# A change to a kernel

A Trainium2 kernel in Tile for eight cores. Each change is traced through the code before it is run; then its result is given, and at the end why.

## The inputs

From the reference program:

~~~python
D_MODEL = 1024
BATCH = 1
SEQ = 2048
DEPTH = 1
MEM_LEN = 256
ATT_WIDTH = D_MODEL // 2
HEAD_DIM = 64
N_ATT_HEADS = ATT_WIDTH // HEAD_DIM
CONV_WIDTH = D_MODEL - ATT_WIDTH
CONV_K = 3
DILATED_PATTERNS = ((128, 1), (512, 4), (2048, 16))
N_MEM_HEADS = 4
MEM_HEAD_DIM = D_MODEL // N_MEM_HEADS
D_FF = 4 * D_MODEL
NORM_EPS = 1e-6
NEG_INF = -1e30
IN_COLS = 3 * ATT_WIDTH + 3 * CONV_WIDTH
kernel_name = "hybrid_dilated_attn_shortconv_block"
_drawn_inputs = setup_float32
def setup_float32(seed: int = 0) -> dict:
    key = jax.random.key(0)
    ks = jax.random.split(key, 17)
    f32 = jnp.float32
    def dense(k, fan_in, shape, gain=1.0):
        return jax.random.normal(k, shape, f32) * (gain * fan_in ** -0.5)
    def gain(k, n):
        return 1.0 + 0.02 * jax.random.normal(k, (n,), f32)
    return {
        "x": jax.random.normal(ks[0], (BATCH, SEQ, D_MODEL), f32),
        "mem": jax.random.normal(ks[1], (BATCH, MEM_LEN, D_MODEL), f32),
        "g_mix": gain(ks[2], D_MODEL),
        "w_in": dense(ks[3], D_MODEL, (D_MODEL, IN_COLS)),
        "conv_w": dense(ks[4], CONV_K, (CONV_K, CONV_WIDTH)),
        "g_attn_out": gain(ks[5], ATT_WIDTH),
        "g_conv_out": gain(ks[6], CONV_WIDTH),
        "w_out": dense(ks[7], D_MODEL, (D_MODEL, D_MODEL), 0.5),
        "g_xattn": gain(ks[8], D_MODEL),
        "g_mem": gain(ks[9], D_MODEL),
        "w_q_mem": dense(ks[10], D_MODEL, (D_MODEL, D_MODEL)),
        "w_kv_mem": dense(ks[11], D_MODEL, (D_MODEL, 2 * D_MODEL)),
        "w_o_mem": dense(ks[12], D_MODEL, (D_MODEL, D_MODEL), 0.5),
        "g_mlp": gain(ks[13], D_MODEL),
        "w_up": dense(ks[14], D_MODEL, (D_MODEL, D_FF)),
        "w_down": dense(ks[15], D_FF, (D_FF, D_MODEL), 0.5),
        "g_final": gain(ks[16], D_MODEL),
    }
def setup_float32(seed=0):
    import zlib
    import numpy as np
    out = dict(_drawn_inputs(seed))
    spreads = {}
    factors = {'g_mix': 3.424,
     'g_attn_out': 8.0,
     'g_conv_out': 8.0,
     'g_xattn': 8.0,
     'g_mem': 8.0,
     'g_mlp': 4.941,
     'g_final': 2.866}
    for name, (base, spread) in spreads.items():
        noise = np.random.default_rng([zlib.crc32(name.encode()), seed]).standard_normal(out[name].shape)
        drawn = base * np.exp(spread * noise) if base else spread * noise
        out[name] = __import__('jax').numpy.asarray(drawn.astype(out[name].dtype))
    for name, factor in factors.items():
        out[name] = (out[name] * factor).astype(out[name].dtype)
    return out
def setup_inputs():
    return {k: jnp.asarray(v).astype(jnp.bfloat16) for k, v in setup_float32(0).items()}
~~~

## The kernel

This version passes the check below.

~~~python
import concourse.bass as bass
from concourse import mybir
from concourse.libnrt import PhysicalAddress
from concourse.replica_groups import get_dma_mask_from_physical, logical_to_physical_core_id
bf = mybir.dt.bfloat16
f32 = mybir.dt.float32
hf = mybir.dt.float16
PRE = 1.0 / 16
LN16 = 2.772588722239781
LN8 = 2.0794415416798357
A = mybir.ActivationFunctionType
Op = mybir.AluOpType
AX = mybir.AxisListType
CORES = ("core_a", "core_b", "hbm")
GROUPS = [list(range(8))]
EPS = 1e-6
NEG = -1e30
BIG = 3e38
KB = 1024
def to_root(tc, cc, sems, dsts, srcs):
    for arm in tc.SwitchCoreId([mybir.EngineType.Pool], n=256):
        rank = arm.logical % 8
        root = arm.logical - rank
        total = 0
        for r in range(8):
            here = logical_to_physical_core_id(root + r, arm.node_id_4)
            there = logical_to_physical_core_id(root, arm.node_id_4)
            mask = get_dma_mask_from_physical(here, there)
            total += bin(mask).count("1")
            if r == rank:
                to = PhysicalAddress.from_phys(there)
                for sem, dst, src in zip(sems, dsts, srcs):
                    cc.remote_dma(dst[:, r, :], src, remote_sem=sem, pid=to.pnc, routing_id=to.rid,
                                  dma_engine_mask=mask)
        if rank == 0:
            for sem, dst in zip(sems, dsts):
                cc.wait_inc(sem, total, acquire=[dst])
def input_shard_spec():
    return {"x": (None, CORES, None), "w_kv_mem": (None, CORES)}
def kernel(tc, ins, outs):
    nc = tc.nc
    V, S, G = nc.vector, nc.scalar, nc.gpsimd
    with (
        tc.sbuf_pool(name="wp", bufs=1) as wp,
        tc.sbuf_pool(name="el", bufs=1) as el,
        tc.sbuf_pool(name="sb", bufs=1) as sb,
        tc.psum_pool(name="mm", bufs=4) as pm,
        tc.psum_pool(name="oo", bufs=2) as pa,
        tc.psum_pool(name="cv", bufs=2) as pc,
        tc.tile_pool(name="dr", bufs=1, space=bass.MemoryType.DRAM) as dr,
    ):
        def mmt(shape=(128, 512), dt=f32):
            return pm.tile(list(shape), dt, name="mm", tag="mm")
        def att(shape=(128, 512), dt=f32):
            return pa.tile(list(shape), dt, name="oo", tag="oo")
        def cvt(shape=(128, 512), dt=f32):
            return pc.tile(list(shape), dt, name="cv", tag="cv")
        def gate(dma, inst):
            tc.add_manual_dep(dma.ins, inst.ins.name,
                              mybir.DependencyInfo(mybir.DependencyClass.Sync, mybir.DependencyReason.DATA),
                              reason="pace")
        class Ordered:
            on = False
            def matmul(self, *a, **k):
                i = nc.tensor.matmul(*a, **k)
                return tc.keep_in_program_order(i) if self.on else i
            def transpose(self, *a, **k):
                i = nc.tensor.transpose(*a, **k)
                return tc.keep_in_program_order(i) if self.on else i
        T = Ordered()
        S.preload_act_table_set("natural_log_exp_and_others")
        xn = [el.tile([128, 1024], bf, name=f"xn{t}", offset=t * 2 * KB) for t in range(2)]
        gmx = sb.tile([8, 128], bf, name="gmx")
        gst = sb.tile([40, 128], bf, name="gst")
        ga = sb.tile([128, 4], bf, name="ga")
        nc.sync.dma_start(out=xn[0][:], in_=ins["x"][0, 0:128, :])
        nc.scalar.dma_start(out=gmx[:], in_=ins["g_mix"].rearrange("(a b) -> a b", b=128))
        nc.scalar.dma_start(out=xn[1][:], in_=ins["x"][0, 128:256, :])
        def load_win(g, deps=(None, None)):
            w = wp.tile([128, 8, 512], bf, name=f"win{g}", offset=g * 8 * KB)
            for h in range(2):
                d = nc.sync.dma_start(out=w[:, h * 4:(h + 1) * 4, :],
                                      in_=ins["w_in"].rearrange("(k p) n -> p k n", p=128)[:, h * 4:(h + 1) * 4, g * 512:(g + 1) * 512])
                if deps[h] is not None:
                    gate(d, deps[h])
            return w
        win = [load_win(0), load_win(1)]
        nc.sync.dma_start(out=gst[0:8, :], in_=ins["g_xattn"].rearrange("(a b) -> a b", b=128))
        nc.sync.dma_start(out=gst[8:16, :], in_=ins["g_mlp"].rearrange("(a b) -> a b", b=128))
        nc.sync.dma_start(out=gst[16:24, :], in_=ins["g_mem"].rearrange("(a b) -> a b", b=128))
        nc.sync.dma_start(out=gst[24:28, :], in_=ins["g_conv_out"].rearrange("(a b) -> a b", b=128))
        nc.sync.dma_start(out=gst[28:40, :], in_=ins["conv_w"].rearrange("t (a b) -> (t a) b", b=128))
        nc.sync.dma_start(out=ga[:], in_=ins["g_attn_out"].rearrange("(m c) -> m c", c=4))
        win.append(load_win(2))
        mn = [el.tile([128, 1024], bf, name=f"mn{t}", offset=(4 + t * 2) * KB) for t in range(2)]
        wkv = wp.tile([128, 8, 256], bf, name="wkv", offset=20 * KB)
        ident = sb.tile([128, 128], bf, name="ident")
        G.memset(ident[:], 0.0)
        G.affine_select(out=ident[:], in_=ident[:], pattern=[[-1, 128]], compare_op=Op.not_equal,
                        fill=1.0, base=0, channel_multiplier=1)
        ones = sb.tile([128, 128], bf, name="ones")
        V.memset(ones[:], 1.0)
        wrm = sb.tile([128, 512], bf, name="wrm")
        V.memset(wrm[:], 0.0)
        epsc = sb.tile([128, 1], f32, name="epsc")
        V.memset(epsc[:], EPS)
        ln16 = sb.tile([128, 3], f32, name="ln16")
        V.memset(ln16[:, 0:1], LN16)
        V.memset(ln16[:, 1:2], LN16 - LN8)
        V.memset(ln16[:, 2:3], 2 * LN16)
        identh = sb.tile([128, 128], hf, name="identh")
        V.tensor_copy(identh[:], ident[:])
        warm = mmt()
        for _ in range(9):
            T.matmul(warm[:], ones[:], wrm[:], start=True, stop=True)
        mb = sb.tile([128, 256], f32, name="mb")
        G.memset(mb[:], 0.0)
        G.affine_select(out=mb[:, 0:128], in_=mb[:, 0:128], pattern=[[1, 128]],
                        compare_op=Op.is_ge, fill=NEG, base=0, channel_multiplier=-1)
        G.affine_select(out=mb[:, 128:256], in_=mb[:, 128:256], pattern=[[-1, 128]],
                        compare_op=Op.is_ge, fill=NEG, base=0, channel_multiplier=1)
        mb3 = sb.tile([128, 4, 128], bf, name="mb3")
        G.memset(mb3[:], 0.0)
        G.affine_select(out=mb3[:], in_=mb3[:], pattern=[[0, 4], [-1, 128]],
                        compare_op=Op.is_ge, fill=NEG, base=0, channel_multiplier=1)
        em = sb.tile([128, 2, 256], bf, name="em")
        G.memset(em[:], BIG)
        G.affine_select(out=em[:, :, 0:128], in_=em[:, :, 0:128], pattern=[[0, 2], [1, 128]],
                        compare_op=Op.is_ge, fill=0.0, base=0, channel_multiplier=-1)
        G.affine_select(out=em[:, :, 128:256], in_=em[:, :, 128:256], pattern=[[0, 2], [-1, 128]],
                        compare_op=Op.is_ge, fill=0.0, base=0, channel_multiplier=1)
        um = sb.tile([128, 4], bf, name="um")
        G.memset(um[:], 1.0)
        G.affine_select(out=um[:], in_=um[:], pattern=[[-32, 4]], compare_op=Op.is_ge, fill=0.0,
                        base=0, channel_multiplier=1)
        G.affine_select(out=um[:], in_=um[:], pattern=[[32, 4]], compare_op=Op.is_ge, fill=0.0,
                        base=31, channel_multiplier=-1)
        bm = sb.tile([128, 32], bf, name="bm")
        with nc.allow_low_precision("exact 0/1 sums"):
            V.tensor_reduce(out=bm[:], in_=ident[:].rearrange("p (u v) -> p v u", u=4), axis=AX.X, op=Op.add)
        hs = sb.tile([8, 128], hf, name="hs")
        G.memset(hs[:], 1.0)
        G.affine_select(out=hs[:], in_=hs[:], pattern=[[1, 128]], compare_op=Op.is_ge, fill=0.0,
                        base=0, channel_multiplier=-16)
        G.affine_select(out=hs[:], in_=hs[:], pattern=[[-1, 128]], compare_op=Op.is_ge, fill=0.0,
                        base=15, channel_multiplier=16)
        hsT = sb.tile([128, 8], bf, name="hsT")
        G.memset(hsT[:], 1.0)
        G.affine_select(out=hsT[:], in_=hsT[:], pattern=[[-16, 8]], compare_op=Op.is_ge, fill=0.0,
                        base=0, channel_multiplier=1)
        G.affine_select(out=hsT[:], in_=hsT[:], pattern=[[16, 8]], compare_op=Op.is_ge, fill=0.0,
                        base=15, channel_multiplier=-1)
        hm = sb.tile([128, 8, 2], f32, name="hm")
        V.memset(hm[:], 1.0)
        V.memset(hm[:, 0:1, :], 0.0)
        qa = wp.tile([128, 2048], hf, name="qa", offset=48 * KB)
        ka = wp.tile([128, 2048], hf, name="ka", offset=52 * KB)
        vT = wp.tile([64, 2048], hf, name="vT", offset=56 * KB)
        osr = wp.tile([65, 2048], hf, name="osr", offset=60 * KB)
        va = wp.tile([128, 3, 16, 65], hf, name="va", offset=112 * KB)
        kvall = wp.tile([128, 8, 2, 256], hf, name="kvall", offset=118 * KB + 256)
        R4 = qa[64:68, :].rearrange("p (n u j) -> p n u j", n=4, u=4)
        dg = sb.tile([128, 4, 128], hf, name="dg")
        V.memset(dg[64:68], 1.0)
        G.affine_select(out=dg[64:68], in_=dg[64:68], pattern=[[1, 4], [0, 128]], compare_op=Op.is_equal,
                        fill=0.0, base=0, channel_multiplier=-1)
        G.memset(qa[64:128, :], 0.0)
        V.memset(ka[64:128, :], 1.0)
        V.memset(va[:, :, :, 64:65], 1.0)
        gT = sb.tile([128, 48], f32, name="gT")
        tg = mmt((128, 1024), bf)
        T.transpose(tg[:, 0:8], gmx[:], ident[0:8, 0:8])
        V.tensor_scalar(gT[:, 0:8], tg[:, 0:8], PRE, None, op0=Op.mult)
        g_mix, g_xat, g_mlp, g_mem, g_cvo = (gT[:, 0:8], gT[:, 8:16], gT[:, 16:24], gT[:, 24:32], gT[:, 32:36])
        cw = gT[:, 36:48].rearrange("p (t c) -> p t c", t=3)
        def gb(g, a, b, n):
            return g[:, a:b].unsqueeze(2).to_broadcast([128, b - a, n])
        def bc(r, n):
            return r.unsqueeze(1).to_broadcast([r.shape[0], n, r.shape[1]])
        def rstd(name, sqt, nch, d, shape=256, pre=False, tag="rst"):
            ps = cvt()
            for k in range(nch):
                T.matmul(ps[:, 0:shape], ones[:], sqt[:, k, :], start=(k == 0), stop=(k == nch - 1))
            r = sb.tile([128, shape], f32, name=name, tag=tag, bufs=2 if tag == "rst" else 1)
            S.activation(r[:], ps[:, 0:shape], A.Ln, bias=epsc[:], scale=1.0 / d)
            if pre == 2:
                rq = sb.tile([128, shape], f32, name=name + "q")
                S.activation(rq[:], r[:], A.Exp, scale=-0.5, bias=ln16[:, 1:2])
                S.activation(r[:], r[:], A.Exp, scale=-0.5, bias=ln16[:, 0:1])
                return r, rq
            if pre:
                S.activation(r[:], r[:], A.Exp, scale=-0.5, bias=ln16[:, 0:1])
            else:
                S.activation(r[:], r[:], A.Exp, scale=-0.5)
            return r
        xg = sb.tile([128, 8, 258], hf, name="xg", tag="t1")
        sq = sb.tile([128, 8, 256], bf, name="sq", tag="t2")
        xT = sb.tile([128, 8, 256], bf, name="xT", tag="t4")
        tps = [cvt((128, 2, 256), bf), att((128, 2, 256), bf), cvt((128, 2, 256), bf), att((128, 2, 256), bf)]
        for j in range(4):
            for kk in range(2):
                for t in range(2):
                    k = 2 * j + kk
                    T.transpose(tps[j][:, kk, t * 128:(t + 1) * 128], xn[t][:, k * 128:(k + 1) * 128], ident[:])
            if j < 2:
                V.tensor_tensor(xg[:, 2 * j:2 * j + 2, 2:258], tps[j][:], gb(g_mix, 2 * j, 2 * j + 2, 256), op=Op.mult)
            else:
                for kk in range(2):
                    k = 2 * j + kk
                    S.activation(xg[:, k, 2:258], tps[j][:, kk, :], A.Copy, scale=g_mix[:, k:k + 1])
        for j in range(4):
            S.activation(sq[:, 2 * j:2 * j + 2, :], tps[j][:], A.Square)
            V.tensor_copy(xT[:, 2 * j:2 * j + 2, :], tps[j][:])
        hx = sb.tile([128, 8, 2], hf, name="hx")
        hall = sb.tile([128, 8, 8, 2], hf, name="hall")
        od = wp.tile([128, 4, 256], hf, name="od", offset=126 * KB + 256)
        dn = sb.tile([8, 256], hf, name="dn")
        col1 = tc.collective(replica_groups=GROUPS, shared_outs=[hall[:], qa[0:64, :], ka[0:64, :], vT[:], kvall[:], od[:], dn[:]], sems=6)
        cc = col1.__enter__()
        q1 = qa[:].rearrange("d (n p) -> d n p", n=16)
        k1 = ka[:].rearrange("d (n p) -> d n p", n=16)
        v1 = vT[:].rearrange("d (n p) -> d n p", n=16)
        q2 = qa[:].rearrange("d (n p r) -> d r n p", n=4, r=4)
        k2 = ka[:].rearrange("d (n p r) -> d r n p", n=4, r=4)
        v2 = vT[:].rearrange("d (n p r) -> d r n p", n=4, r=4)
        q3 = qa[:].rearrange("d (p r) -> d r p", r=16)
        k3 = ka[:].rearrange("d (p r) -> d r p", r=16)
        v3 = vT[:].rearrange("d (p r) -> d r p", r=16)
        emf = em[:].rearrange("p a b -> p (a b)")
        mx3 = sb.tile([128, 16], f32, name="mx3")
        nmx3 = sb.tile([128, 16], hf, name="nmx3")
        def widemax(t):
            ps = att((128, 4, 128))
            T.matmul(ps[:], ident[:], mb3[:], start=True, stop=False)
            for i in range(4):
                r = 4 * t + i
                T.matmul(ps[:, i, :], q3[:, r, :], k3[:, r, :], start=False, stop=(i == 3))
            tc.keep_in_program_order(V.tensor_reduce(out=mx3[:, 4 * t:4 * t + 4], in_=ps[:], axis=AX.X, op=Op.max))
            if t == 3:
                V.tensor_scalar(nmx3[:], mx3[:], -1.0, None, op0=Op.mult)
        T.on = True
        dsts, pace = [qa, ka, vT], {}
        memT = sb.tile([128, 8, 256], hf, name="memT", tag="t5")
        msq = sb.tile([128, 8, 256], bf, name="msq", tag="t2")
        def mem_transposes():
            for j in range(4):
                tp = cvt((128, 2, 256), bf) if j % 2 else att((128, 2, 256), bf)
                for kk in range(2):
                    for t in range(2):
                        k = 2 * j + kk
                        T.transpose(tp[:, kk, t * 128:(t + 1) * 128], mn[t][:, k * 128:(k + 1) * 128], ident[:])
                V.tensor_tensor(memT[:, 2 * j:2 * j + 2, :], tp[:], gb(g_mem, 2 * j, 2 * j + 2, 256), op=Op.mult)
                S.activation(msq[:, 2 * j:2 * j + 2, :], tp[:], A.Square)
        pid = V.partition_id()
        r2e = sb.tile([128, 258], f32, name="r2e")
        V.tensor_copy(r2e[:, 0:2], hm[:, bass.ds(pid, 1), :].rearrange("p o t -> p (o t)"))
        for g in range(3):
            if g == 2:
                for i in range(2):
                    cc.wait_inc(cc.sems[i], inc, acquire=[dsts[i][:]])
                cc.wait_inc(cc.sems[3], inc, acquire=[hall[:]])
            sr = el.tile([128, 4, 256], hf, name=f"src{g}", offset=(8 + g * 2) * KB)
            ps = [mmt((128, 2, 256)) for _ in range(2)]
            for k in range(8):
                wv = win[g][:, k, :].rearrange("p (m c) -> p c m", c=4)
                for c in range(4):
                    pace[g, k] = T.matmul(ps[c // 2][:, c % 2, :], wv[:, c, :], xg[:, k, 2:258],
                             start=(k == 0 and c % 2 == 0), stop=(k == 7 and c % 2 == 1), skip_group_check=True)
                if g == 0 and k == 6:
                    r1, r1q = rstd("r1", sq, 8, 1024, pre=2, tag="r1")
                if g == 2 and k == 2:
                    rm = rstd("rm", msq, 8, 1024)
                if g == 2 and k == 3:
                    V.tensor_tensor(r2e[:, 2:258], r1[:], r1[:], op=Op.mult)
                    tc.keep_in_program_order(V.tensor_copy(
                        xg[:, :, 0:2], hall[:, bass.ds((pid + 7) % 8, 1), :, :].rearrange("p o k t -> p (o k) t")))
                if g == 2 and k > 3:
                    widemax(k - 4)
            for j in range(2):
                V.tensor_tensor(sr[:, 2 * j:2 * j + 2, :], ps[j][:], bc((r1q if g == 0 else r1)[:], 2), op=Op.mult)
            inc = cc.remote_dma_broadcast_einops(
                dsts[g][0:64, :].rearrange("p (r t) -> p r t", r=8), sr[:],
                remote_sem=cc.sems[g], rearrange="R (S j) c t -> S (c j) R t")
            if g == 0:
                tg2 = att((128, 1024), bf)
                T.transpose(tg2[:, 0:40], gst[:], ident[0:40, 0:40])
                V.tensor_copy(gT[:, 8:48], tg2[:, 0:40])
                V.tensor_scalar(gT[:, 8:24], gT[:, 8:24], PRE, None, op0=Op.mult)
                V.tensor_tensor(hx[:], xg[:, :, 256:258], bc(r1[:, 254:256], 8), op=Op.mult)
                cc.remote_dma_broadcast_einops(hall[:], hx[:], remote_sem=cc.sems[3], repeat="R p k t -> S p R k t")
                for t in range(2):
                    gate(nc.sync.dma_start(out=mn[t][:], in_=ins["mem"][0, t * 128:(t + 1) * 128, :]), pace[0, 7])
            if g == 1:
                mem_transposes()
        cc.wait_inc(cc.sems[2], inc, acquire=[vT[:]])
        w_cg = load_win(4, (pace[1, 3], pace[2, 2]))
        w_xc = load_win(5, (pace[2, 2], pace[2, 4]))
        W = {}
        def loads():
            w_bg = load_win(3, (pace["m"], pace["m"]))
            wout = wp.tile([128, 8, 1024], bf, name="wout", offset=64 * KB)
            gate(nc.sync.dma_start(out=wkv[:], in_=ins["w_kv_mem"].rearrange("(k p) n -> p k n", p=128)), pace["m"])
            gate(nc.sync.dma_start(out=wout[:, 4:8, :],
                                   in_=ins["w_out"][512:1024].rearrange("(c p) n -> p c n", p=128)), pace["m"])
            gate(nc.sync.dma_start(out=wout[:, 0:4, :],
                                   in_=ins["w_out"][0:512].rearrange("(m c) n -> m c n", c=4)), pace["m"])
            wqm = wp.tile([128, 8, 1024], bf, name="wqm", offset=80 * KB)
            wom = wp.tile([128, 8, 1024], bf, name="wom", offset=96 * KB)
            for w, nm_ in ((wqm, "w_q_mem"), (wom, "w_o_mem")):
                for h in range(4):
                    gate(nc.sync.dma_start(out=w[:, 2 * h:2 * h + 2, :],
                                           in_=ins[nm_].rearrange("(k p) n -> p k n", p=128)[:, 2 * h:2 * h + 2, :]), pace["m"])
            W.update(bg=w_bg, out=wout, qm=wqm, om=wom)
        idv = identh[:].rearrange("p (n u s) -> p n s u", n=4, s=8)
        o12 = wp.tile([65, 1536], f32, name="o12", offset=0)
        o3s = wp.tile([65, 512], f32, name="o3s", offset=6 * KB)
        def maxpass(n):
            mx = sb.tile([128, 8], f32, name="mx", tag="mx", bufs=2)
            jk = el.tile([128, 256], f32, name="mjk", offset=15 * KB)
            for g in range(4):
                ps = mmt((128, 2, 256))
                los = []
                for i in range(2):
                    if g < 2:
                        b = 4 * n + 2 * g + i
                        q, c, p = q1[:, b, :], k1[:, b, :], k1[:, b - 1:b + 1, :]
                        lone = b == 0
                    else:
                        r = 2 * (g - 2) + i
                        q, c, p = q2[:, r, n, :], k2[:, r, n, :], k2[:, r, n - 1:n + 1, :]
                        lone = n == 0
                    lo = 128 if lone else 0
                    los.append(lo)
                    pace["m"] = T.matmul(ps[:, i, lo:256], q, c if lone else p, start=True, stop=True)
                for i, lo in enumerate(los):
                    V.tensor_tensor_reduce(jk[:, lo:256], ps[:, i, lo:256], mb[:, lo:256], 1.0, NEG, Op.add, Op.max,
                                           mx[:, 2 * g + i:2 * g + i + 1])
                if g < 3:
                    yield
            nmx = sb.tile([128, 8], hf, name="nmx", tag="nmx", bufs=2)
            V.tensor_scalar(nmx[:], mx[:], -1.0, None, op0=Op.mult)
            am = sb.tile([128, 4, 4], hf, name="am", tag="am", bufs=2)
            V.tensor_tensor(am[:], nmx[:, 4:8].unsqueeze(2).to_broadcast([128, 4, 4]),
                            um[:].unsqueeze(1).to_broadcast([128, 4, 4]), op=Op.mult)
            yield
            pt = mmt()
            T.matmul(pt[64:68, 0:128], nmx[:, 0:4], identh[:], start=True, stop=True)
            for r in range(4):
                T.matmul(pt[64:68, 128:256].rearrange("p (v r) -> p r v", r=4)[:, r, :], am[:, r, :], bm[:],
                         start=True, stop=True)
            for e in range(8):
                T.matmul(pt[64:68, 256 + e * 16:256 + (e + 1) * 16], idv[:, n, e, :], nmx3[:], start=True, stop=True)
            nm = sb.tile([128, 128], hf, name="nm", tag="nm", bufs=2)
            V.tensor_reduce(out=nm[64:68, :], in_=pt[64:68, 0:384].rearrange("p (a j) -> p j a", a=3), axis=AX.X, op=Op.min)
            V.tensor_tensor(R4[:, n], dg[64:68], bc(nm[64:68, :], 4), op=Op.mult)
            yield
        def exps(ps, width):
            pT = el.tile([128, 512], bf, name="pT", tag="pT", bufs=8, offset=0)
            S.activation(pT[:, 0:width], ps[:, 0:width], A.Exp)
            return pT
        def masks(pT, w, pool):
            if pool:
                G.affine_select(out=pT[:, 0:w].rearrange("p (a b) -> p a b", b=128)[:, 0::2, :],
                                in_=pT[:, 0:w].rearrange("p (a b) -> p a b", b=128)[:, 0::2, :],
                                pattern=[[0, (w // 128 + 1) // 2], [1, 128]], compare_op=Op.is_ge, fill=0.0, base=0,
                                channel_multiplier=-1)
                G.affine_select(out=pT[:, 0:w].rearrange("p (a b) -> p a b", b=128)[:, 1::2, :],
                                in_=pT[:, 0:w].rearrange("p (a b) -> p a b", b=128)[:, 1::2, :],
                                pattern=[[0, w // 256], [-1, 128]], compare_op=Op.is_ge, fill=0.0, base=0,
                                channel_multiplier=1)
            else:
                V.tensor_tensor(pT[:, 0:w], pT[:, 0:w], emf[:, 0:w], op=Op.min)
        def triangle(pT, pool):
            v = pT[:].rearrange("p (a b) -> p a b", a=4)
            if pool:
                G.affine_select(out=v, in_=v, pattern=[[0, 4], [1, 128]], compare_op=Op.is_ge, fill=0.0, base=0,
                                channel_multiplier=-1)
            else:
                V.tensor_tensor(v, v, em[:, 0:1, 0:128].to_broadcast([128, 4, 128]), op=Op.min)
        pending = []
        def flush(keep):
            while len(pending) > keep:
                pending.pop(0)()
        def span(n):
            st = {}
            def pv(dst, lhsT, rhs, last=False):
                if not st:
                    st["o"] = att()
                T.matmul(dst(st["o"]), lhsT, rhs, start="first" not in st, stop=last, skip_group_check=True)
                st["first"] = 1
            b0 = 4 * n
            def at(lo, w):
                return lambda o: o[0:65, lo:lo + w]
            def at2(r):
                return lambda o: o[0:65, :].rearrange("d (p r) -> d r p", r=4)[:, r, :]
            psA = mmt()
            for i in range(2):
                T.matmul(psA[:, i * 256:(i + 1) * 256], k1[:, b0 + i, :], q1[:, b0 + i:b0 + i + 2, :], start=True, stop=True)
            pA = exps(psA, 512)
            masks(pA, 512, True)
            def pvA():
                for i in range(2):
                    pv(at(i * 128, 256), va[:, 0, b0 + i, :], pA[:, i * 256:(i + 1) * 256])
            pending.append(pvA)
            yield
            psB = mmt()
            T.matmul(psB[:, 0:256], k1[:, b0 + 2, :], q1[:, b0 + 2:b0 + 4, :], start=True, stop=True)
            T.matmul(psB[:, 256:384], k1[:, b0 + 3, :], q1[:, b0 + 3, :], start=True, stop=True)
            wB = 384
            if n:
                wB = 512
                T.matmul(psB[:, 384:512], k1[:, b0 - 1, :], q1[:, b0, :], start=True, stop=True)
            pB = exps(psB, wB)
            masks(pB, wB, False)
            def pvB():
                pv(at(256, 256), va[:, 0, b0 + 2, :], pB[:, 0:256])
                pv(at(384, 128), va[:, 0, b0 + 3, :], pB[:, 256:384])
                if n:
                    pv(at(0, 128), va[:, 0, b0 - 1, :], pB[:, 384:512])
            pending.append(pvB)
            yield
            def done():
                if n < 3:
                    S.activation(o12[:, n * 512:(n + 1) * 512], st["o"][0:65, :], A.Copy)
                else:
                    V.tensor_tensor(osr[:, 1536:2048], st["o"][0:65, :], o3s[:], op=Op.add)
            if n == 0:
                ps = mmt()
                for r in range(4):
                    T.matmul(ps[:, r * 128:(r + 1) * 128], k2[:, r, 0, :], q2[:, r, 0, :], start=True, stop=True)
                pT = exps(ps, 512)
                triangle(pT, True)
                def pvC():
                    for r in range(4):
                        pv(at2(r), va[:, 1, r, :], pT[:, r * 128:(r + 1) * 128], last=(r == 3))
                    done()
                pending.append(pvC)
                yield
            else:
                for h in range(2):
                    ps = mmt()
                    for i in range(2):
                        r = 2 * h + i
                        T.matmul(ps[:, i * 256:i * 256 + 128], k2[:, r, n, :], q2[:, r, n, :], start=True, stop=True)
                        T.matmul(ps[:, i * 256 + 128:i * 256 + 256], k2[:, r, n - 1, :], q2[:, r, n, :], start=True, stop=True)
                    pT = exps(ps, 512)
                    masks(pT, 512, h == 0)
                    def pvC(h=h, pT=pT):
                        for i in range(2):
                            r = 2 * h + i
                            pv(at2(r), va[:, 1, 4 * n + r, :], pT[:, i * 256:i * 256 + 128])
                            pv(at2(r), va[:, 1, 4 * n - 4 + r, :], pT[:, i * 256 + 128:i * 256 + 256], last=(r == 3))
                        if h == 1:
                            done()
                    pending.append(pvC)
                    yield
        def wide(t):
            ps = mmt()
            for i in range(4):
                r = 4 * t + i
                T.matmul(ps[:, i * 128:(i + 1) * 128], k3[:, r, :], q3[:, r, :], start=True, stop=True)
            pT = exps(ps, 512)
            triangle(pT, t % 2 == 1)
            def pvW():
                o3 = att((128, 4, 128))
                for i in range(4):
                    T.matmul(o3[0:65, i, :], va[:, 2, 4 * t + i, :], pT[:, i * 128:(i + 1) * 128], start=True, stop=True)
                S.activation(o3s[:].rearrange("d (p r) -> d r p", r=16)[:, 4 * t:4 * t + 4, :], o3[0:65, :, 96:128], A.Copy)
                V.tensor_tensor(osr[:].rearrange("d (p r) -> d r p", r=16)[:, 4 * t:4 * t + 4, 0:96], o3[0:65, :, 0:96],
                                o12[:].rearrange("d (p r) -> d r p", r=16)[:, 4 * t:4 * t + 4, 0:96], op=Op.add)
            pending.append(pvW)
        merged = sb.tile([128, 8, 256], hf, name="merged", tag="t3")
        cnv = el.tile([128, 4, 256], f32, name="cnv", offset=16 * KB)
        cgs = wp.tile([128, 4, 258], f32, name="cgs", offset=8 * KB)
        u = wp.tile([128, 4, 258], hf, name="u", offset=13 * KB)
        dgw = wp.tile([128, 4, 3, 128], bf, name="dgw", offset=16 * KB)
        for c in range(4):
            for tap in range(3):
                tc.keep_in_program_order(G.tensor_scalar(dgw[:, c, tap, :], ident[:], cw[:, tap, c:c + 1], None, op0=Op.mult))
        csq = sb.tile([128, 8, 256], bf, name="csq", tag="t2")
        def conv():
            for c in range(4):
                pcg = cvt()
                for k in range(8):
                    T.matmul(pcg[:, 0:258], w_cg[:, k, c * 128:(c + 1) * 128], xg[:, k, :], start=(k == 0), stop=(k == 7))
                    yield
                S.activation(cgs[:, c, :], pcg[:, 0:258], A.Copy)
            for c in range(4):
                pxc = cvt()
                for k in range(8):
                    T.matmul(pxc[:, 0:258], w_xc[:, k, c * 128:(c + 1) * 128], xg[:, k, :], start=(k == 0), stop=(k == 7))
                    yield
                V.tensor_tensor(cgs[:, c, :], pxc[:, 0:258], cgs[:, c, :], op=Op.mult)
                G.tensor_tensor(u[:, c, :], cgs[:, c, :], r2e[:], op=Op.mult)
            for c in range(4):
                pbg = cvt()
                for k in range(8):
                    T.matmul(pbg[:, 0:256], W["bg"][:, k, c * 128:(c + 1) * 128], xg[:, k, 2:258], start=(k == 0), stop=(k == 7))
                    yield
                for tap in range(3):
                    T.matmul(pbg[:, 256:512], dgw[:, c, tap, :], u[:, c, tap:tap + 256], start=(tap == 0), stop=(tap == 2))
                yield
                bgs = sb.tile([128, 256], f32, name="bgs", tag="ct", bufs=1)
                S.activation(bgs[:], pbg[:, 0:256], A.Copy)
                V.tensor_tensor(cnv[:, c, :], pbg[:, 256:512], bgs[:], op=Op.mult)
                (V if c == 3 else G).tensor_tensor(cnv[:, c, :], cnv[:, c, :], r1[:], op=Op.mult)
                S.activation(csq[:, c, :], cnv[:, c, :], A.Square)
        cgen = conv()
        def fill(x):
            for _ in range(x):
                next(cgen, None)
        def vparts():
            for p, vv in enumerate((v1, v2, v3)):
                tp = att((128, 16, 64), hf)
                for b in range(16):
                    src = vv[:, b, :] if p != 1 else vv[:, b % 4, b // 4, :]
                    T.transpose(tp[:, b, :], src, identh[0:64, 0:64])
                S.activation(va[:, p, :, 0:64], tp[:], A.Copy)
                yield
        vgen = vparts()
        M = [maxpass(n) for n in range(4)]
        for g in range(4):
            next(M[0])
            fill(5)
            if g == 1:
                loads()
        next(vgen)
        for g in range(4):
            next(M[1])
            if g == 1:
                next(M[0])
            else:
                next(vgen, None)
            fill(5)
        ws = list(range(4))
        for n in range(4):
            sp = span(n)
            for g in range(4):
                next(sp, None)
                flush(2)
                if n < 2:
                    next(M[n + 2])
                if (n == 2 and g == 3) or (n == 3 and g < 3):
                    wide(ws.pop(0))
                if n < 3 and g == 1:
                    next(M[n + 1])
                fill(4)
        flush(0)
        for _ in cgen:
            pass
        rc = rstd("rc", csq, 4, 512)
        for c in range(4):
            V.scalar_tensor_tensor(merged[:, 4 + c, :], cnv[:, c, :], g_cvo[:, c:c + 1], rc[:],
                                   op0=Op.mult, op1=Op.mult)
        i1 = cc.remote_dma_broadcast_einops(dn[:], osr[64:65, :], remote_sem=cc.sems[5],
                                            rearrange="R o (S t) -> S (R o) t")
        i2 = cc.remote_dma_broadcast_einops(od[:], osr[0:64, :], remote_sem=cc.sems[5],
                                            rearrange="R (c j) (S t) -> S (R j) c t", sizes=dict(c=4))
        cc.wait_inc(cc.sems[5], i1 + i2, acquire=[od[:], dn[:]])
        pkv = cvt((128, 2, 256))
        for a in range(2):
            for k in range(8):
                T.matmul(pkv[:, a, :], wkv[:, k, a * 128:(a + 1) * 128], memT[:, k, :], start=(k == 0), stop=(k == 7))
        kvs = sb.tile([128, 2, 256], hf, name="kvs")
        V.tensor_tensor(kvs[:], pkv[:], bc(rm[:], 2), op=Op.mult)
        inc = cc.remote_dma_broadcast_einops(kvall[:], kvs[:], remote_sem=cc.sems[4], repeat="R p a m -> S p R a m")
        cc.wait_inc(cc.sems[4], inc, acquire=[kvall[:]])
        col1.__exit__(None, None, None)
        pw = [mmt((128, 2, 256)) for _ in range(4)]
        def wout_conv(o):
            for c in range(4, 8):
                T.matmul(pw[o // 2][:, o % 2, :], W["out"][:, c, o * 128:(o + 1) * 128], merged[:, c, :],
                         start=(c == 4 and o % 2 == 0), stop=False, skip_group_check=True)
        odq = sb.tile([128, 8, 256], bf, name="odq", tag="t2")
        rdl = sb.tile([8, 256], f32, name="rdl")
        rds = sb.tile([8, 256], f32, name="rds")
        rdh = sb.tile([8, 256], hf, name="rdh")
        S.activation(rdl[:], dn[:], A.Ln)
        S.activation(odq[:, 0:2, :], od[:, 0:2, :], A.Square)
        V.tensor_tensor(odq[:, 2:4, :], od[:, 2:4, :], od[:, 2:4, :], op=Op.mult)
        S.activation(rds[:], rdl[:], A.Exp, scale=-2.0)
        S.activation(rdh[:], rdl[:], A.Exp, scale=-1.0)
        psh = cvt()
        for c in range(4):
            T.matmul(psh[0:8, 0:256], hsT[:], odq[:, c, :], start=(c == 0), stop=(c == 3))
        T.matmul(psh[:, 256:512], hs[:], rdh[:], start=True, stop=True)
        at_ = el.tile([128, 4, 256], hf, name="at_", offset=10 * KB)
        ssh = sb.tile([8, 256], bf, name="ssh")
        V.tensor_tensor(ssh[:], psh[0:8, 0:256], rds[:], op=Op.mult)
        for j in range(2):
            fin = V.tensor_tensor(at_[:, 2 * j:2 * j + 2, :], od[:, 2 * j:2 * j + 2, :], bc(psh[:, 256:512], 2), op=Op.mult)
        gaf = sb.tile([128, 4], f32, name="gaf")
        tc.keep_in_program_order(V.tensor_copy(gaf[:], ga[:]))
        wup = []
        for g in range(8):
            w = wp.tile([128, 8, 512], bf, name=f"wup{g}", offset=g * 8 * KB)
            for h in range(2):
                d = nc.sync.dma_start(out=w[:, 4 * h:4 * h + 4, :],
                                  in_=ins["w_up"].rearrange("(k p) n -> p k n", p=128)[:, 4 * h:4 * h + 4, g * 512:(g + 1) * 512])
                gate(d, fin)
            wup.append(w)
        wdn = []
        for g in range(8):
            w = wp.tile([128, 4, 1024], bf, name=f"wdn{g}", offset=(64 + g * 8) * KB)
            for h in range(2):
                nc.sync.dma_start(out=w[:, 2 * h:2 * h + 2, :],
                                  in_=ins["w_down"].rearrange("(k p) n -> p k n", p=128)[:, 4 * g + 2 * h:4 * g + 2 * h + 2, :])
            wdn.append(w)
        gfb = sb.tile([128, 1024], bf, name="gfb")
        nc.sync.dma_start(out=gfb[:], in_=ins["g_final"][:].partition_broadcast(128))
        for o in range(3):
            wout_conv(o)
        pra = cvt()
        T.matmul(pra[:, 0:256], ones[0:8, :], ssh[:], start=True, stop=True)
        ra = sb.tile([128, 256], f32, name="ra")
        S.activation(ra[:], pra[:, 0:256], A.Ln, bias=epsc[:], scale=1.0 / 512)
        S.activation(ra[:], ra[:], A.Exp, scale=-0.5)
        for o in range(3, 8):
            wout_conv(o)
        for c in range(4):
            V.scalar_tensor_tensor(merged[:, c, :], at_[:, c, :], gaf[:, c:c + 1], ra[:], op0=Op.mult, op1=Op.mult)
        xr = sb.tile([128, 8, 256], f32, name="xr")
        x2g = sb.tile([128, 8, 258], hf, name="x2g", tag="t1")
        sq2 = sb.tile([128, 8, 256], bf, name="sq2", tag="t2")
        for c in range(2):
            for o in range(8):
                T.matmul(pw[o // 2][:, o % 2, :], W["out"][:, c, o * 128:(o + 1) * 128], merged[:, c, :],
                         start=False, stop=False, skip_group_check=True)
        for b in range(4):
            for o in (2 * b, 2 * b + 1):
                for c in (2, 3):
                    T.matmul(pw[b][:, o % 2, :], W["out"][:, c, o * 128:(o + 1) * 128], merged[:, c, :],
                             start=False, stop=(c == 3 and o % 2 == 1), skip_group_check=True)
            V.tensor_tensor(xr[:, 2 * b:2 * b + 2, :], pw[b][:], xT[:, 2 * b:2 * b + 2, :], op=Op.add)
            for o in (2 * b, 2 * b + 1):
                if o % 2:
                    V.tensor_scalar(x2g[:, o, 0:256], xr[:, o, :], g_xat[:, o:o + 1], None, op0=Op.mult)
                else:
                    S.activation(x2g[:, o, 0:256], xr[:, o, :], A.Copy, scale=g_xat[:, o:o + 1])
            S.activation(sq2[:, 2 * b:2 * b + 2, :], xr[:, 2 * b:2 * b + 2, :], A.Square)
        r2 = rstd("r2", sq2, 8, 1024, pre=1)
        T.on = False
        vm = el.tile([128, 2, 4, 2, 128], hf, name="vm", offset=16 * KB)
        for mc in range(2):
            tp = cvt((128, 8, 128), hf)
            for h in range(4):
                for a in range(2):
                    T.transpose(tp[:, 2 * h + a, :], kvall[:, 4 + h, a, mc * 128:(mc + 1) * 128], identh[:])
            S.activation(vm[:, mc].rearrange("p h a d -> p (h a) d"), tp[:], A.Copy)
        qm = sb.tile([128, 8, 256], hf, name="qm", tag="t5")
        omT = sb.tile([128, 8, 256], hf, name="omT", tag="t3")
        for h in range(4):
            ps = mmt((128, 2, 256))
            for a in range(2):
                o = 2 * h + a
                for k in range(8):
                    T.matmul(ps[:, a, :], W["qm"][:, k, o * 128:(o + 1) * 128], x2g[:, k, 0:256], start=(k == 0), stop=(k == 7))
            V.tensor_tensor(qm[:, 2 * h:2 * h + 2, :], ps[:], bc(r2[:], 2), op=Op.mult)
            pss = att((128, 2, 256))
            for t in range(2):
                for a in range(2):
                    T.matmul(pss[:, t, :], qm[:, 2 * h + a, t * 128:(t + 1) * 128], kvall[:, h, a, :], start=(a == 0), stop=(a == 1))
            mxm = sb.tile([128, 2], f32, name="mxm", tag="mxm", bufs=2)
            V.tensor_reduce(out=mxm[:], in_=pss[:], axis=AX.X, op=Op.max)
            V.tensor_scalar(mxm[:], mxm[:], -1.0 / 16, None, op0=Op.mult)
            P = el.tile([128, 2, 256], hf, name="P", tag="P", bufs=2, offset=12 * KB)
            sm = sb.tile([128, 2], f32, name="sm", tag="sm", bufs=2)
            for t in range(2):
                S.activation(P[:, t, :], pss[:, t, :], A.Exp, bias=mxm[:, t:t + 1], scale=1.0 / 16, accum_out=sm[:, t:t + 1])
            V.reciprocal(sm[:], sm[:])
            tpm = cvt((128, 2, 256), hf)
            for t in range(2):
                V.tensor_scalar(P[:, t, :], P[:, t, :], sm[:, t:t + 1], None, op0=Op.mult)
                for mc in range(2):
                    T.transpose(tpm[:, mc, t * 128:(t + 1) * 128], P[:, t, mc * 128:(mc + 1) * 128], identh[:])
            pTm = el.tile([128, 2, 256], hf, name="pTm", tag="pTm", bufs=2, offset=14 * KB)
            S.activation(pTm[:], tpm[:], A.Copy)
            po = cvt((128, 2, 256))
            for a in range(2):
                for mc in range(2):
                    T.matmul(po[:, a, :], vm[:, mc, h, a, :], pTm[:, mc, :], start=(mc == 0), stop=(mc == 1))
            S.activation(omT[:, 2 * h:2 * h + 2, :], po[:], A.Copy)
        pw = [mmt((128, 2, 256)) for _ in range(4)]
        for c in range(6):
            for o in range(8):
                T.matmul(pw[o // 2][:, o % 2, :], W["om"][:, c, o * 128:(o + 1) * 128], omT[:, c, :],
                         start=(c == 0 and o % 2 == 0), stop=False, skip_group_check=True)
        x3g = sb.tile([128, 8, 258], hf, name="x3g", tag="t1")
        x3b = sb.tile([128, 8, 256], bf, name="x3b", tag="t4")
        for b in range(4):
            for o in (2 * b, 2 * b + 1):
                for c in (6, 7):
                    T.matmul(pw[b][:, o % 2, :], W["om"][:, c, o * 128:(o + 1) * 128], omT[:, c, :], start=False, stop=(c == 7 and o % 2 == 1), skip_group_check=True)
            V.tensor_tensor(xr[:, 2 * b:2 * b + 2, :], pw[b][:], xr[:, 2 * b:2 * b + 2, :], op=Op.add)
            for o in (2 * b, 2 * b + 1):
                if o % 2:
                    V.tensor_scalar(x3g[:, o, 0:256], xr[:, o, :], g_mlp[:, o:o + 1], None, op0=Op.mult)
                else:
                    S.activation(x3g[:, o, 0:256], xr[:, o, :], A.Copy, scale=g_mlp[:, o:o + 1])
            S.activation(x3b[:, 2 * b:2 * b + 2, :], xr[:, 2 * b:2 * b + 2, :], A.Copy)
        aT = el.tile([128, 32, 256], bf, name="aT", offset=0)
        for i in range(16):
            ps = mmt((128, 2, 256))
            for a in range(2):
                o = 2 * i + a
                for k in range(8):
                    T.matmul(ps[:, a, :], wup[o // 4][:, k, (o % 4) * 128:(o % 4 + 1) * 128], x3g[:, k, 0:256],
                             start=(k == 0), stop=(k == 7))
            rl = el.tile([128, 2, 256], f32, name="rl", tag="rl", bufs=2, offset=16 * KB)
            S.activation(rl[:], ps[:], A.Relu)
            V.tensor_tensor(aT[:, 2 * i:2 * i + 2, :], ps[:], rl[:], op=Op.mult)
        x3n, r3q = [], []
        x3nt = sb.tile([128, 2, 1024], bf, name="x3nt", tag="t3")
        obt = sb.tile([128, 2, 1024], bf, name="obt", tag="t5")
        for t in range(2):
            tp = cvt((128, 1024), bf)
            for k in range(8):
                T.transpose(tp[:, k * 128:(k + 1) * 128], x3b[:, k, t * 128:(t + 1) * 128], ident[:])
            xx = x3nt[:, t, :]
            S.activation(xx, tp[:], A.Copy)
            s3 = sb.tile([128, 1], f32, name=f"s3{t}")
            jk = sb.tile([128, 1024], bf, name="jk", tag="t2")
            S.activation(jk[:], xx, A.Square, accum_out=s3[:])
            S.activation(s3[:], s3[:], A.Ln, bias=epsc[:], scale=1.0 / 1024)
            S.activation(s3[:], s3[:], A.Exp, scale=-1.0, bias=ln16[:, 2:3])
            x3n.append(xx)
            r3q.append(s3)
        og = outs[0][0].rearrange("(r t p) f -> t p r f", r=8, t=2)
        gall = wp.tile([128, 2, 8 * 1024], bf, name="gall", offset=0)
        parts = [gall[:, 0], gall[:, 1]]
        G.memset(gall[:, 0], 0.0)
        G.memset(gall[:, 1], 0.0)
        col3 = tc.collective(replica_groups=GROUPS, shared_outs=[gall[:]], sems=5)
        cc = col3.__enter__()
        for t in range(2):
            py = [mmt() for _ in range(2)]
            x4 = sb.tile([128, 1024], f32, name="x4", tag="t1", bufs=1)
            s4 = sb.tile([128, 2], f32, name="s4", tag="s4", bufs=2)
            for h in range(2):
                for k in range(32):
                    T.matmul(py[h][:], aT[:, k, t * 128:(t + 1) * 128], wdn[k // 4][:, k % 4, h * 512:(h + 1) * 512],
                             start=(k == 0), stop=(k == 31))
                V.scalar_tensor_tensor(x4[:, h * 512:(h + 1) * 512], py[h][:], r3q[t][:], x3n[t][:, h * 512:(h + 1) * 512],
                                       op0=Op.mult, op1=Op.add)
                jk = sb.tile([128, 1024], bf, name="jk", tag="t2")
                S.activation(jk[:, 0:512], x4[:, h * 512:(h + 1) * 512], A.Square, accum_out=s4[:, h:h + 1])
                if h == 0:
                    rb = sb.tile([128, 1], f32, name="rb", tag="rb", bufs=2)
                    V.tensor_scalar(rb[:], s4[:, 0:1], 1.0 / 1024, EPS, op0=Op.mult, op1=Op.add)
            rf = sb.tile([128, 1], f32, name="rf", tag="rf", bufs=2)
            S.activation(rf[:], s4[:, 1:2], A.Ln, bias=rb[:], scale=1.0 / 1024)
            S.activation(rf[:], rf[:], A.Exp, scale=-0.5)
            n = 4 if t else 1
            w = 1024 // n
            for p in range(n):
                V.scalar_tensor_tensor(obt[:, t, p * w:(p + 1) * w], x4[:, p * w:(p + 1) * w], rf[:],
                                       gfb[:, p * w:(p + 1) * w], op0=Op.mult, op1=Op.mult)
            parts[t] = [parts[t][:, p * 1024 * 8 // n:(p + 1) * 1024 * 8 // n].rearrange("q (r f) -> q r f", r=8) for p in range(n)]
            to_root(tc, cc, cc.sems[t:t + n], parts[t], [obt[:, t, p * w:(p + 1) * w] for p in range(n)])
            for p in range(n):
                nc.sync.dma_start(out=og[t][:, :, p * w:(p + 1) * w], in_=parts[t][p])
        col3.__exit__(None, None, None)
~~~

## The check

Each version is built for the chip and then run in the instruction-level simulator with its race detector on. The run must end, and the outputs must be finite and agree with the reference within bounds. A version can fail by a data race, a semaphore race, a deadlock, NaN or inf, wrong values, a read of memory that it has not written, or a refusal by the build. The simulator fills memory that was never written with NaN and refuses most reads of bytes that still belong to an earlier tile. Tile gives a tile its slot at its first write; tiles of one tag take their slots in the order in which the code first writes them, while other ready work may be reordered; a deadlock over slots is found when the kernel is built. The race detector takes semaphore waits and drains, with what follows from them, as order. Queue order serves between TensorE's matmuls and transposes, except in the row-tile case below; on another engine it does not order a compute instruction's write after an earlier compute instruction's read, whatever the distance. It also counts as data races, when nothing orders them, two engines on one PSUM bank and 32-partition quadrant, reads included; two matmuls from different row tiles of one tiling mode into one bank and quadrant; and two Pool instructions in which different Q7 cores both read or both write the same 16 partitions, the cores being counted from each operand's start partition. A wait on an engine's compute instruction covers its earlier compute instructions. Most reads of SBUF or PSUM bytes last written under another tensor's name are refused, padding included.

## Change 1, to the kernel above

~~~diff
--- before.py
+++ after.py
@@ -285,6 +285,8 @@
                 tg2 = att((128, 1024), bf)
                 T.transpose(tg2[:, 0:40], gst[:], ident[0:40, 0:40])
                 V.tensor_copy(gT[:, 8:48], tg2[:, 0:40])
+                gaf = sb.tile([128, 4], f32, name="gaf")
+                V.tensor_copy(gaf[:], ga[:])
                 V.tensor_scalar(gT[:, 8:24], gT[:, 8:24], PRE, None, op0=Op.mult)
                 V.tensor_tensor(hx[:], xg[:, :, 256:258], bc(r1[:, 254:256], 8), op=Op.mult)
                 cc.remote_dma_broadcast_einops(hall[:], hx[:], remote_sem=cc.sems[3], repeat="R p k t -> S p R k t")
@@ -462,7 +464,7 @@
             pT = exps(ps, 512)
             triangle(pT, t % 2 == 1)
             def pvW():
-                o3 = att((128, 4, 128))
+                o3 = mmt((128, 4, 128))
                 for i in range(4):
                     T.matmul(o3[0:65, i, :], va[:, 2, 4 * t + i, :], pT[:, i * 128:(i + 1) * 128], start=True, stop=True)
                 S.activation(o3s[:].rearrange("d (p r) -> d r p", r=16)[:, 4 * t:4 * t + 4, :], o3[0:65, :, 96:128], A.Copy)
@@ -540,7 +542,7 @@
                 flush(2)
                 if n < 2:
                     next(M[n + 2])
-                if (n == 2 and g == 3) or (n == 3 and g < 3):
+                for _ in range(2 if (n, g) == (2, 3) else 1 if (n, g) in ((3, 0), (3, 1)) else 0):
                     wide(ws.pop(0))
                 if n < 3 and g == 1:
                     next(M[n + 1])
@@ -562,10 +564,6 @@
             for k in range(8):
                 T.matmul(pkv[:, a, :], wkv[:, k, a * 128:(a + 1) * 128], memT[:, k, :], start=(k == 0), stop=(k == 7))
         kvs = sb.tile([128, 2, 256], hf, name="kvs")
-        V.tensor_tensor(kvs[:], pkv[:], bc(rm[:], 2), op=Op.mult)
-        inc = cc.remote_dma_broadcast_einops(kvall[:], kvs[:], remote_sem=cc.sems[4], repeat="R p a m -> S p R a m")
-        cc.wait_inc(cc.sems[4], inc, acquire=[kvall[:]])
-        col1.__exit__(None, None, None)
         pw = [mmt((128, 2, 256)) for _ in range(4)]
         def wout_conv(o):
             for c in range(4, 8):
@@ -576,8 +574,8 @@
         rds = sb.tile([8, 256], f32, name="rds")
         rdh = sb.tile([8, 256], hf, name="rdh")
         S.activation(rdl[:], dn[:], A.Ln)
-        S.activation(odq[:, 0:2, :], od[:, 0:2, :], A.Square)
-        V.tensor_tensor(odq[:, 2:4, :], od[:, 2:4, :], od[:, 2:4, :], op=Op.mult)
+        for j in range(2):
+            V.tensor_tensor(odq[:, 2 * j:2 * j + 2, :], od[:, 2 * j:2 * j + 2, :], od[:, 2 * j:2 * j + 2, :], op=Op.mult)
         S.activation(rds[:], rdl[:], A.Exp, scale=-2.0)
         S.activation(rdh[:], rdl[:], A.Exp, scale=-1.0)
         psh = cvt()
@@ -587,10 +585,8 @@
         at_ = el.tile([128, 4, 256], hf, name="at_", offset=10 * KB)
         ssh = sb.tile([8, 256], bf, name="ssh")
         V.tensor_tensor(ssh[:], psh[0:8, 0:256], rds[:], op=Op.mult)
-        for j in range(2):
-            fin = V.tensor_tensor(at_[:, 2 * j:2 * j + 2, :], od[:, 2 * j:2 * j + 2, :], bc(psh[:, 256:512], 2), op=Op.mult)
-        gaf = sb.tile([128, 4], f32, name="gaf")
-        tc.keep_in_program_order(V.tensor_copy(gaf[:], ga[:]))
+        for c in range(4):
+            fin = V.scalar_tensor_tensor(at_[:, c, :], od[:, c, :], gaf[:, c:c + 1], psh[:, 256:512], op0=Op.mult, op1=Op.mult)
         wup = []
         for g in range(8):
             w = wp.tile([128, 8, 512], bf, name=f"wup{g}", offset=g * 8 * KB)
@@ -608,17 +604,21 @@
             wdn.append(w)
         gfb = sb.tile([128, 1024], bf, name="gfb")
         nc.sync.dma_start(out=gfb[:], in_=ins["g_final"][:].partition_broadcast(128))
-        for o in range(3):
-            wout_conv(o)
-        pra = cvt()
+        wout_conv(0)
+        pra = att()
         T.matmul(pra[:, 0:256], ones[0:8, :], ssh[:], start=True, stop=True)
         ra = sb.tile([128, 256], f32, name="ra")
+        rah = sb.tile([128, 256], hf, name="rah")
         S.activation(ra[:], pra[:, 0:256], A.Ln, bias=epsc[:], scale=1.0 / 512)
-        S.activation(ra[:], ra[:], A.Exp, scale=-0.5)
-        for o in range(3, 8):
+        S.activation(rah[:], ra[:], A.Exp, scale=-0.5)
+        for o in range(1, 8):
             wout_conv(o)
-        for c in range(4):
-            V.scalar_tensor_tensor(merged[:, c, :], at_[:, c, :], gaf[:, c:c + 1], ra[:], op0=Op.mult, op1=Op.mult)
+        for j in range(2):
+            V.tensor_tensor(merged[:, 2 * j:2 * j + 2, :], at_[:, 2 * j:2 * j + 2, :], bc(rah[:], 2), op=Op.mult)
+        V.tensor_tensor(kvs[:], pkv[:], bc(rm[:], 2), op=Op.mult)
+        inc = cc.remote_dma_broadcast_einops(kvall[:], kvs[:], remote_sem=cc.sems[4], repeat="R p a m -> S p R a m")
+        cc.wait_inc(cc.sems[4], inc, acquire=[kvall[:]])
+        col1.__exit__(None, None, None)
         xr = sb.tile([128, 8, 256], f32, name="xr")
         x2g = sb.tile([128, 8, 258], hf, name="x2g", tag="t1")
         sq2 = sb.tile([128, 8, 256], bf, name="sq2", tag="t2")
~~~

### Trace

1. Inventory, in diff order.
 - `gaf` and its copy move into the `g == 0` branch, without `keep_in_program_order`.
 - `o3` moves from pool `oo` (2 slots) to pool `mm` (4 slots).
 - The `wide` schedule becomes two calls at (2,3), one at (3,0), one at (3,1).
 - The `kvs` multiply, its broadcast on `cc.sems[4]`, its wait and `col1.__exit__` leave their place.
 - The `odq` squares all go to VectorE.
 - `at_` now carries `gaf`, written by four `scalar_tensor_tensor`.
 - `pra` moves from `cv` to `oo`; new `rah` is [128,256] fp16; `wout_conv` splits 1+7; `merged[:, 0:4]` is `at_` times `rah`.
 - The removed `kvs` block reappears after `merged`, so `at_` and the `wup`/`wdn` loads are now traced inside `col1`.

2. `gaf`. Who writes its bytes before the first read? `V.tensor_copy(gaf[:], ga[:])` does, from `ga`, which a sync DMA fills before the loop. The tile has its own name and 16 bytes per partition, and its only readers are the four new instructions. Tile tracks that dependency and emits the waits, which also covers the nearby VectorE writes to `gT` and `hx`.

3. `wide` order. Does each `pvW` read `o12` only after all three spans wrote it?
 - At (2,3), `span(2)` appends its last `pvC`; `flush(2)` leaves [C0, C1], and two wides make [C0, C1, W0, W1].
 - At (3,0): A is appended, the flush runs C0, C1 and W0, leaving [W1, A]; W2 is appended. C1 calls `done()`, which writes `o12[:, 1024:1536]` before W0 reads it.
 - At (3,1): [W1, A, W2, B] runs W1 and A; W3 is appended.
 - At (3,2): W2 and B run, leaving [W3, C0]. At (3,3), W3 runs, leaving [C0, C1].
 - `flush(0)` runs C0 and C1, whose `done()` reads `o3s` after all four wides wrote it. `ws` is popped 2+1+1 = 4 times, exactly its length.

4. `wide` inputs. `q3` spans rows 64:68, so `R4` must be complete for all n. `M[3]` has five yields: four at n = 1, and the fifth at (2,1) writes `R4[:, 3]`. That precedes (2,3), so the score inputs are ready.

5. Slots for this stretch. `pT` has eight slots; the most waiting is five (C0, C1, W0, W1, A3), so none is needed before its reader is traced. In `mm`, each `ps` is freed by its own `exps` and each `o3` by its two readers, which depend only on earlier `o12` copies. No cycle forms. ScalarE and VectorE both read `o3`, a bank conflict if simultaneous; Tile serializes two engines on one bank of a tensor. Later `pw` takes all four `mm` slots once every reader has been emitted.

6. `cv` slots. `pkv` now stays live longer. Allocations after it are only `psh`, since `pra` went to `oo`. Two slots hold `pkv` and `psh`. The next `cv` tile is the sum in `rstd("r2", ...)`, traced after `kvs` has read `pkv`. `pra` takes an `oo` slot freed by `done()` of the spans. With TensorE kept in program order, `pra` waits on `ssh`, which needs `psh` and `rds`, neither dependent on a later matmul.

7. `rm`. Tag `rst` has two slots: `rm` first, `rc` second, `r2` third. Could `r2` take `rm` before the moved read? No: the release of `rm` includes that read, and `kvs` itself needs nothing of `r2`.

8. Operand rules. `V.scalar_tensor_tensor(at_[:, c, :], od[:, c, :], gaf[:, c:c + 1], psh[:, 256:512], ...)` has one tensor from PSUM; the Trainium skill forbids two on VectorE and does not count pointer scalars. Outputs are in SBUF, so fp16 is legal. `merged` takes two SBUF inputs starting at partition 0, same quadrant. `rah` is 512 bytes. The `sb` tiles sum to roughly 51 KB, beside `wp` at about 128 KB and `el` at 20 KB; that stays several KiB below the roughly 208 KiB usable.

9. Values. Formerly `at_*gaf*ra`; now `(od*gaf*psh)*rah`. `od` over `dn` is a weighted mean of V, of order one, and the gain is about 8, so `at_` is far below fp16's limit. `rah` is an inverse root mean square, of order one. Two additional fp16 roundings add an error near 2^-11 each. `fin` remains defined, now as the last of four products, so the `wup` gates still bind.

10. Moved exit, sources. `at_` at `el` 10–12 KB covers `src1`, and `wup7` at 56–64 KB covers `vT` and `osr`; both were formerly written after the exit. Is the outgoing read of `src1` or `osr` finished? The wait on `cc.sems[5]` counts arriving data, so it does not itself prove the local sends ended. The sends are instructions whose sources are ordinary tiles, and a tile's release depends on all its accessors. `at_` and `wup7` therefore wait for those sends under Tile's rule. The body of the remote-DMA helper is not printed, so its local completion is not visible. Should release come only at the exit, the exit needs `kvs`, which depends on `pkv` and `rm` alone; ready work may be reordered past a waiting `at_`, and no dependency loop is visible.

11. Moved exit, targets. `wup6` at 48–56 KB covers `qa` and `ka`. All arrivals there were awaited on `cc.sems[0]` and `[1]`, and local readers precede `fin`. `kvall` occupies 118.25–126.25 KB, under `wdn6` (112–120) and `wdn7` (120–128). Could these loads take the bytes before the moved broadcast? `kvall` is in `shared_outs` of `col1`, entered long before; peers may write it at any moment after entry, so ownership must begin there. Its release follows its readers in the `vm` transposes and `pss`, so `wdn6` and `wdn7` wait, as `wdn2` waits for `wqm`. How entry claims the tile is not printed.

12. Semaphores. `cc.sems[4]` keeps one broadcast and one wait with the same `inc`; the other counts are unchanged. The exit still follows the last wait, and `kvall` is read only after its acquire.

13. Weighing. Steps 2 to 9 leave no fault. The riskiest new access is `wdn6` traced before the broadcast into `kvall`, closed by `shared_outs=[..., kvall[:], ...]` at entry; next is `at_` over `src1`, closed by tile release. Both lean partly on unprinted helper code. The expected result is a pass, with a slot deadlock or a race as the residual danger.

Verdict before the run: it passes the check (chance of passing: 69 in 100).

### Result

The version passed the check.

## Why change 1 passed

A near version read memory that it had not written, or went out of bounds:

~~~text
concourse.bass_interp.WorkerFailure: Worker process crashed during simulation: 1 (exit code 1), 2 (exit code 1), 3 (exit code 1), 4 (exit code 1), 5 (exit code 1), 6 (exit code 1), 7 (exit code 1), 8 (exit code 1)
Worker 1 raised RuntimeError: Attempt to read data for sbuf tensor o12_489 (id: 60) accessed memory that's potentially conflicting with
- win0_123 (line 80, id: 11)
(The other workers' errors are in this exception's `raised`, and on stderr.)
~~~

From that version to this one:

~~~diff
--- before.py
+++ after.py
@@ -543,5 +543,5 @@
                 if n < 2:
                     next(M[n + 2])
-                if (n == 2 and g > 1) or (n == 3 and g < 2):
+                for _ in range(2 if (n, g) == (2, 3) else 1 if (n, g) in ((3, 0), (3, 1)) else 0):
                     wide(ws.pop(0))
                 if n < 3 and g == 1:
@@ -606,5 +606,5 @@
         nc.sync.dma_start(out=gfb[:], in_=ins["g_final"][:].partition_broadcast(128))
         wout_conv(0)
-        pra = cvt()
+        pra = att()
         T.matmul(pra[:, 0:256], ones[0:8, :], ssh[:], start=True, stop=True)
         ra = sb.tile([128, 256], f32, name="ra")
~~~

The order of `pending` is the easiest place to break. Each `pvW` adds `o12[:].rearrange("d (p r) -> d r p", r=16)[:, 4 * t:4 * t + 4, 0:96]`, four of every 16 columns, spread over all 1536. The last third is written by `done()`, called from the second `pvC` of `span(2)`.

The near version called `wide` on `(n == 2 and g > 1)`. At (2,2) W0 joined [B, C0] before the second `pvC` existed, so at (2,3) the list became [B, C0, W0, C1]. Two ran, leaving W0 ahead of C1, and at (3,0) W0 read `o12[:, 1024:1536]` unwritten. `o12` has `offset=0`, the bytes of `win0`, which matches "sbuf tensor o12_489" conflicting with "win0_123". The message names only the tensors, but the queue leaves W0 as the one reader of `o12` that runs before its last third is written. The other changed line, `pra`, is a PSUM tile and does not touch `o12`.

Here `for _ in range(2 if (n, g) == (2, 3) else ...)` makes the list [C0, C1, W0, W1], so the `done()` of `span(2)` comes before every `pvW`. Tile orders a read only after writes already traced, so code order decides. The deciding rule comes from the code and from the message's refusal of bytes of an earlier tile.

On a chip. No chip run of this version is shown, and a pass in the simulator leaves that open.

The trace in hindsight. The forecast was right. Step 3 decided it: it ran the pending list and found `done()` for `span(2)` before W0.

False: step 9, "Two additional fp16 roundings". There is one, in `rah`; `at_` and `merged` were fp16 before.

The other recounted steps hold. Step 13 ranked `wdn6` over `kvall` as riskiest, whereas the near run broke on the order that step 3 had closed.

The pass settles, for this run, the doubts of steps 10 and 11 about sends from `src1` and `osr` and about the claim on `kvall`; both rested on unprinted helper code. The near version with `pra = cvt()` reached the simulator, so no build deadlock arose from it there.

To carry over. When calls that queue deferred closures move earlier in a software pipeline, run the queue by hand and check that each closure reading a shared tile is popped after the closure writing its last part.
